# A change to a kernel

A Trainium2 kernel in Tile for eight cores. Each change is traced through the code before it is run; then its result is given, and at the end why.

## The inputs

From the reference program:

~~~python
D_MODEL = 2048
BATCH = 1
SEQ = 1024
DEPTH = 1
D_MIX = D_MODEL
POOL_WIDTH = D_MIX // 2
N_POOL_GROUPS = 4
POOL_GROUP_WIDTH = POOL_WIDTH // N_POOL_GROUPS
POOL_WINDOWS = (2, 4, 8, 16)
ATTN_WIDTH = D_MIX - POOL_WIDTH
HEAD_DIM = 128
N_HEADS = ATTN_WIDTH // HEAD_DIM
N_KV_HEADS = 2
HEAD_GROUP = N_HEADS // N_KV_HEADS
IDX_HEADS = 16
IDX_DIM = 64
TOPK_MAX = 256
ATTN_BLOCK = 128
N_BUCKETS = 32
MAX_DISTANCE = 128
N_GROUPS = 4
EXPERTS_PER_GROUP = 8
N_EXPERTS = N_GROUPS * EXPERTS_PER_GROUP
TOPK_EXPERTS = 2
D_EXPERT = D_MODEL // 4
MOE_BLOCK = 128
EPS = 1e-6
NEG_INF = -1e30
P_IN = (POOL_WIDTH + N_HEADS * HEAD_DIM + 2 * N_KV_HEADS * HEAD_DIM
        + IDX_HEADS * IDX_DIM + IDX_DIM + IDX_HEADS)
kernel_name = "hybrid_pool_dsa_hmoe_block"
_drawn_inputs = setup_float32
def setup_float32(seed: int = 0) -> dict:
    key = jax.random.key(0)
    ks = jax.random.split(key, 20)
    f32 = jnp.float32
    nrm = lambda k, shape, sc: jax.random.normal(k, shape, f32) * sc
    return {
        "x": nrm(ks[0], (BATCH, SEQ, D_MODEL), 1.0),
        "c": nrm(ks[1], (BATCH, D_MODEL), 1.0),
        "w_ada": nrm(ks[2], (DEPTH, D_MODEL, 6 * D_MODEL), 0.5 * D_MODEL ** -0.5),
        "b_ada": nrm(ks[3], (DEPTH, 6 * D_MODEL), 0.02),
        "g_mix": 1.0 + nrm(ks[4], (DEPTH, D_MODEL), 0.05),
        "w_in": nrm(ks[5], (DEPTH, D_MODEL, P_IN), D_MODEL ** -0.5),
        "w_pool": nrm(ks[6], (DEPTH, N_POOL_GROUPS, POOL_GROUP_WIDTH, POOL_GROUP_WIDTH), POOL_GROUP_WIDTH ** -0.5),
        "pool_scale": 1.0 + nrm(ks[7], (DEPTH, POOL_WIDTH), 0.1),
        "rel_bias": nrm(ks[8], (N_BUCKETS, N_HEADS), 0.5),
        "w_out": nrm(ks[9], (DEPTH, D_MIX, D_MODEL), D_MIX ** -0.5),
        "g_ffn": 1.0 + nrm(ks[10], (DEPTH, D_MODEL), 0.05),
        "w_group": nrm(ks[11], (DEPTH, D_MODEL, N_GROUPS), D_MODEL ** -0.5),
        "b_group": nrm(ks[12], (DEPTH, N_GROUPS), 0.01),
        "w_router": nrm(ks[13], (DEPTH, D_MODEL, N_EXPERTS), D_MODEL ** -0.5),
        "b_router": nrm(ks[14], (DEPTH, N_EXPERTS), 0.01),
        "w_gate": nrm(ks[15], (DEPTH, N_EXPERTS, D_MODEL, D_EXPERT), D_MODEL ** -0.5),
        "w_up": nrm(ks[16], (DEPTH, N_EXPERTS, D_MODEL, D_EXPERT), D_MODEL ** -0.5),
        "w_down": nrm(ks[17], (DEPTH, N_EXPERTS, D_EXPERT, D_MODEL), D_EXPERT ** -0.5),
        "g_final": 1.0 + nrm(ks[18], (D_MODEL,), 0.05),
    }
def setup_float32(seed=0):
    import zlib
    import numpy as np
    out = dict(_drawn_inputs(seed))
    spreads = {}
    factors = {'g_mix': 3.957, 'rel_bias': 4.409, 'g_ffn': 3.101, 'b_group': 8.0, 'b_router': 8.0}
    for name, (base, spread) in spreads.items():
        noise = np.random.default_rng([zlib.crc32(name.encode()), seed]).standard_normal(out[name].shape)
        drawn = base * np.exp(spread * noise) if base else spread * noise
        out[name] = __import__('jax').numpy.asarray(drawn.astype(out[name].dtype))
    for name, factor in factors.items():
        out[name] = (out[name] * factor).astype(out[name].dtype)
    return out
def setup_inputs():
    return {k: jnp.asarray(v).astype(jnp.bfloat16) for k, v in setup_float32(0).items()}
~~~

## The kernel

This version passes the check below. Parts that the changes do not touch are left out, as marked.

~~~python
import math
from contextlib import ExitStack
import numpy as np
import ml_dtypes
import concourse.bass as bass
from concourse import mybir
from concourse.libnrt import (
    PhysicalAddress,
    get_dma_mask_from_physical,
    logical_to_physical_core_id,
)
from concourse.kernels.custom_comms.mesh import (
# ... lines 13 to 15 left out
BF = mybir.dt.bfloat16
# ... lines 17 to 27 left out
NEG = -1e30
TOPK = 256
N_BISECT = 14
MP = [(0, 256), (256, 512), (768, 512), (1280, 512), (1792, 256)]
# ... lines 32 to 34 left out
def input_shard_spec():
    return {
        "x": (None, CORES, None),
        "c": (None, CORES),
        "w_ada": (None, CORES, None),
        "w_gate": (None, CORES, None, None),
        "w_up": (None, CORES, None, None),
# ... lines 42 to 48 stand in the diff
    b = np.where(d < 16, d, large)
    return (np.arange(32)[:, None] == b[None, :]).astype(bf16)
def _pool_tables():
    tab = np.zeros((8, 128, 4, 2, 128), np.float32)
    t = np.arange(128)
    for pid in range(8):
        for g, w in enumerate((2, 4, 8, 16)):
            cnt = np.minimum(128 * pid + t + 1, w).astype(np.float32)
            inv = (np.float32(1) / cnt).astype(np.float32)
            win = (t[:, None] <= t[None, :]) & (t[:, None] > t[None, :] - w)
            W = (win * inv[None, :] - np.eye(128, dtype=np.float32))[::-1]
            tab[pid, :, g, 0] = W
            if pid > 0:
                rel = -1 - np.arange(16)
                P = (rel[:, None] > t[None, :] - w) * inv[None, :]
                tab[pid, 16 * (pid - 1):16 * pid, g, 1] = P
    return tab.reshape(8, 128, 4 * 2 * 128).astype(np.float16)
def kernel(tc, ins, outs):
    with tc.manual_schedule(engines={mybir.EngineType.PE, mybir.EngineType.SP}):
        emit(tc, ins, outs)
def emit(tc, ins, outs):
    nc = tc.nc
    V, S, PE, G, SP = nc.vector, nc.scalar, nc.tensor, nc.gpsimd, nc.sync
# ... lines 72 to 76 left out
    d_oh = nc.inline_tensor(_bucket_onehot(), name="k_oh")
# ... lines 78 to 85 left out
    pid = nc.partition_id()
    def dbg(name, ap):
        if DBG is None:
            return
        t = nc.dram_tensor("dbg_" + name, list(ap.shape), ap.dtype)
        G.dma_start(out=t[:], in_=ap)
    def after(inst, *deps):
        for d in deps:
            tc.add_manual_dep(inst.ins, d.ins.name, mybir.DependencyInfo(
                mybir.DependencyClass.Sync, mybir.DependencyReason.DATA), reason="issue order")
        return inst
    with tc.sbuf_pool(name="w", bufs=5) as wp, tc.sbuf_pool(name="p", bufs=1) as pool, ExitStack() as late, \
            tc.psum_pool(name="ps", bufs=2) as psb, tc.psum_pool(name="ps2", bufs=4) as pss, \
            tc.tile_pool(name="dr", bufs=1, space=bass.MemoryType.DRAM) as dr:
        def T(shape, dt, name, bufs=1, tag=None):
            return pool.tile(shape, dt, name=name, tag=tag or name, bufs=bufs)
# ... lines 102 to 105 left out
        def A1(shape, dt, name, bufs=1, tag=None):
            return pool1.tile(shape, dt, name=name, tag=tag or name, bufs=bufs)
        def A(shape, dt, name, bufs=1, tag=None):
            return cur[0].tile(shape, dt, name=name, tag=tag or name, bufs=bufs)
        def f4k(shape, dt, name):
            return A1(shape, dt, name, bufs=4, tag="f4k")
        def W(name, second=False):
            return wpools[1 if second else 0].tile([128, 8192], BF, name=name, tag="w")
        def PB(name, shape=(128, 1024), dt=F32):
            return psb.tile(list(shape), dt, name=name, tag="big")
        def PS(name, shape=(128, 512), dt=F32):
            return pss.tile(list(shape), dt, name=name, tag="sm")
# ... lines 118 to 136 left out
        S.dma_start(out=cT[:], in_=ins["c"][0].rearrange("(k p) -> p k", p=128), allow_slow_non_contiguous=True)
# ... lines 138 to 140 left out
        S.dma_start(out=pidc[:], in_=d_pid[bass.ds(pid, 1)].rearrange("o p f -> (o p) f"))
        identf, antif = pidc[:, 32:160], pidc[:, 160:288]
        bias_rows = T([128, 128], BF, "bias_rows")
        G.dma_start(out=bias_rows[0:96, :], in_=ins["b_ada"][0].rearrange("(r f) -> r f", f=128))
        G.dma_start(out=bias_rows[96:112, :], in_=ins["g_mix"][0].rearrange("(r f) -> r f", f=128))
        G.dma_start(out=bias_rows[112:128, :], in_=ins["g_ffn"][0].rearrange("(r f) -> r f", f=128))
        cb = T([128, 512], BF, "cb")
        S.dma_start(out=cb[:], in_=d_cbf[:])
        ident, J, triu_t, ones_t = (cb[:, i * 128:(i + 1) * 128] for i in range(4))
        wa = {}
        def load_ada(s, *deps):
# ... lines 152 to 154 left out
            for h in range(4):
                c0 = s * 4096 + h * 1024
# ... lines 157 to 165 left out
        V.tensor_copy(out=cf[:], in_=cT[:])
        ce = T([128, 2], F32, "ce")
        V.tensor_scalar(out=ce[:], in0=cf[:], scalar1=-1.0, scalar2=80.0, op0=ALU.mult, op1=ALU.min)
        S.activation(out=ce[:], in_=ce[:], func=ACT.Exp)
        V.tensor_scalar(out=ce[:], in0=ce[:], scalar1=1.0, scalar2=None, op0=ALU.add)
        V.reciprocal(out=ce[:], in_=ce[:])
        sil = T([128, 2], F32, "sil")
        V.tensor_tensor(out=sil[:], in0=cf[:], in1=ce[:], op=ALU.mult)
        silb = T([128, 2, 2], BF, "silb")
        V.tensor_copy(out=silb[:, :, 0], in_=sil[:])
        V.tensor_tensor(out=silb[:, :, 1], in0=sil[:], in1=silb[:, :, 0], op=ALU.subtract)
        modT = T([128, 96], F32, "modT")
        def mod_section(slot0, nslots, mid=None):
# ... lines 179 to 191 left out
            c0 = slot0 * 32
# ... lines 193 to 221 left out
        S.activation(out=xn, in_=xb[:], func=ACT.Square, accum_out=ss1[:])
# ... lines 223 to 238 left out
        V.scalar_tensor_tensor(out=a1[:], in0=modT[:, 16:32], scalar=1.0, in1=bT[:, 96:112], op0=ALU.add, op1=ALU.mult)
# ... lines 240 to 254 left out
        def proj_steps(ps, wv, n, act_t, cut=16, cs=slice(None)):
# ... lines 256 to 295 left out
        for _ in range(16):
            next(c0_steps)
        psB = proj(wB_t[:], 80, "psB")
        kif = A1([128, 144], F32, "kif")
        kif_i = S.copy(out=kif[:, 0:64], in_=psB[:, 0:64])
        S.copy(out=kif[:, 64:144], in_=psB[:, 0:80])
        wi = kif[:, 128:144]
        for _ in range(8):
            next(c0_steps)
        psKi = PS("psKi", (128, 128))
        PE.transpose(psKi[:], kif[:, 0:128], antif)
        payi = A1([128, 256], BF, "payi")
        S.copy(out=payi[:, 0:128], in_=psKi[:])
        V.tensor_tensor(out=payi[:, 128:256], in0=psKi[:], in1=payi[:, 0:128], op=ALU.subtract)
        kvi = A1([128, 8, 256], BF, "kvi", tag="kvi")
# ... lines 311 to 318 stand in the diff
        after(G.dma_start(out=poolw[:].rearrange("p a b c -> p (a b c)"),
                          in_=d_pool[bass.ds(pid, 1)].rearrange("o p f -> (o p) f")), kif_i)
        wpool = A1([128, 4, 2, 256], BF, "wpool")
        after(G.dma_start(out=wpool[:], in_=ins["w_pool"][0].rearrange("g (k p) d -> p g k d", p=128)), kif_i)
        psc_r = T([8, 128], BF, "psc_r")
        after(G.dma_start(out=psc_r[:], in_=ins["pool_scale"][0].rearrange("(r f) -> r f", f=128)), kif_i)
        wr = T([128, 16, 36], BF, "wr")
        after(G.dma_start(out=wr[:, :, 0:4], in_=ins["w_group"][0].rearrange("(k p) n -> p k n", p=128),
                          allow_slow_non_contiguous=True), kif_i)
        after(G.dma_start(out=wr[:, :, 4:36], in_=ins["w_router"][0].rearrange("(k p) n -> p k n", p=128),
                          allow_slow_non_contiguous=True), kif_i)
        rbb = T([128, 36], BF, "rbb")
        after(G.dma_start(out=rbb[:, 0:4], in_=ins["b_group"][0:1, :].to_broadcast([128, 4])), kif_i)
        after(G.dma_start(out=rbb[:, 4:36], in_=ins["b_router"][0:1, :].to_broadcast([128, 32])), kif_i)
        qin = f4k([128, 16, 2, 64], BF, "qin")
        qiT = A1([128, 16, 128], BF, "qiT")
        def qi_evac(ps, half):
# ... lines 336 to 348 left out
        S.activation(out=awi[:], in_=wi, func=ACT.Abs)
        S.activation(out=swi[:], in_=wi, func=ACT.Sign)
# ... lines 351 to 354 left out
        G.tensor_tensor(out=h16[:], in0=hhi[:], in1=hlo[:], op=ALU.add)
# ... lines 356 to 362 left out
        def kv_exchange(pay, vhl, kf):
            psV = PS("psV")
            PE.matmul(psV[:], lhsT=J, rhs=vhl[:], start=True, stop=True)
            S.copy(out=pay[:, 512:1024], in_=psV[:])
# ... lines 367 to 369 left out
            kT = f4k([128, 256], F32, "kT")
            payv = pay[:, 0:512].rearrange("p (a two b) -> p a two b", a=2, two=2)
            S.copy(out=payv[:, :, 0, :], in_=psK[:].rearrange("p (a b) -> p a b", a=2))
            S.copy(out=kT[:], in_=psK[:])
            G.tensor_tensor(out=payv[:, :, 1, :], in0=kT[:].rearrange("p (a b) -> p a b", a=2), in1=payv[:, :, 0, :],
                            op=ALU.subtract)
            tile_mesh_allgather_device(tc, kvt[:], pay[:], "R p f -> S p R f", replica_groups=RG, stream="kvt")
        def work():
            psA = PS("psA")
            yield from proj_steps(psA, wA, 512, (hhi, hlo))
            pay = A1([128, 1024], BF, "pay")
            kf = f4k([128, 512], F32, "kf")
            S.copy(out=kf[:], in_=psA[:])
# ... lines 383 to 394 stand in the diff
                for m, _ in enumerate(proj_steps(ps, wG[half], 512, (h16,))):
                    if half == 0 and m == 12:
                        kv_exchange(pay, vhl, kf)
                    yield
                S.copy(out=u16[:, half * 512:(half + 1) * 512], in_=ps[:])
            tile_mesh_allgather_device(tc, halo[:], u16[0:16], "R p f -> S (R p) f", replica_groups=RG, stream="halo")
            qf = f4k([128, 1024], F32, "qf")
            for half in range(2):
# ... lines 403 to 411 stand in the diff
                    PE.transpose(ps[:, j * 128:(j + 1) * 128], qf[:, (q + j) * 128:(q + j + 1) * 128], identf)
                hv = qhi[:, q:q + 4, :].rearrange("p a b -> p (a b)")
# ... lines 414 to 433 stand in the diff
            V.tensor_tensor(out=wrs[:, 1], in0=wrf[:], in1=wrs[:, 0], op=ALU.subtract)
            V.tensor_copy(out=g2b[:, 0], in_=modT[:, 80:96])
            V.tensor_tensor(out=g2b[:, 1], in0=modT[:, 80:96], in1=g2b[:, 0], op=ALU.subtract)
            shb = T([128, 2, 16], BF, "shb")
            V.tensor_copy(out=shb[:, 0], in_=sh2)
            V.tensor_tensor(out=shb[:, 1], in0=sh2, in1=shb[:, 0], op=ALU.subtract)
            psc_l = PS("ps_lgc", (128, 36))
            for i in range(2):
                for k in range(16):
# ... lines 443 to 453 stand in the diff
            for _ in range(n):
                if next(filler, 0) == 0:
                    return False
            return True
        psC1 = PS("psC1")
        c1_steps = proj_steps(psC1, wC[1], 512, (hhi, hlo))
        for n, _ in enumerate(c1_steps):
# ... lines 461 to 463 left out
        score = A1([128, 1024], F32, "score")
        keyf = f4k([128, 1024], F32, "keyf")
        G.iota(keyf[:], pattern=[[1, 1024]], base=0, channel_multiplier=0, allow_small_or_imprecise_dtypes=True)
        for h in range(16):
            if h == 3:
                qi_transposes(1)
            ps = PB(f"ps_sc{h}")
# ... lines 471 to 475 left out
            rl = f4k([128, 1024], F32, f"rl{h}")
            S.activation(out=rl[:], in_=ps[:], func=ACT.Relu, scale=awi[:, h:h + 1])
            if h == 0:
                V.tensor_scalar(out=score[:], in0=rl[:], scalar1=swi[:, 0:1], scalar2=None, op0=ALU.mult)
            else:
                V.scalar_tensor_tensor(out=score[:], in0=rl[:], scalar=swi[:, h:h + 1], in1=score[:],
# ... lines 482 to 488 stand in the diff
            V.tensor_reduce(out=lo_t[:], in_=score[:], axis=X, op=ALU.min)
            V.tensor_scalar(out=keyf[:], in0=keyf[:], scalar1=pidc[:, 0:1], scalar2=NEG, op0=ALU.is_gt, op1=ALU.mult)
            V.tensor_tensor(out=score[:], in0=score[:], in1=keyf[:], op=ALU.add)
            V.tensor_reduce(out=hi_t[:], in_=score[:], axis=X, op=ALU.max)
            cntj = f4k([128, 1024], F32, "cntj")
# ... lines 494 to 497 left out
            V.tensor_tensor(out=hi_t[:], in0=hi_t[:], in1=lo_t[:], op=ALU.subtract)
            V.tensor_scalar(out=wid[:], in0=pidc[:, 2:3 + N_BISECT], scalar1=hi_t[:], scalar2=None, op0=ALU.mult)
            V.tensor_tensor(out=mid[:], in0=lo_t[:], in1=wid[:, 0:1], op=ALU.add)
            yield
            for it in range(N_BISECT):
                w1 = wid[:, it + 1:it + 2]
                V.tensor_scalar(out=cntj[:], in0=score[:], scalar1=mid[:], scalar2=0.0, op0=ALU.is_ge, op1=ALU.add,
# ... lines 505 to 510 left out
            V.tensor_scalar(out=cntj[:], in0=score[:], scalar1=mid[:], scalar2=0.0, op0=ALU.is_ge, op1=ALU.add,
                            accum_out=cnt[:])
            low = f4k([128, 1024], F32, "low")
            V.scalar_tensor_tensor(out=low[:], in0=cntj[:], scalar=2 * NEG, in1=score[:], op0=ALU.mult, op1=ALU.add)
# ... lines 515 to 517 left out
            for j in range(8):
                V.memset(idx8[:, j:j + 1], float(TOPK - 1 - j))
            e8 = T([128, 8], F32, "e8")
            thr = T([128, 1], F32, "thr")
            last_cnt = V.tensor_scalar(out=cnt[:], in0=cnt[:], scalar1=float(TOPK - 8), scalar2=None, op0=ALU.max)
            V.tensor_scalar(out=e8[:], in0=idx8[:], scalar1=cnt[:], scalar2=None, op0=ALU.is_equal)
            V.tensor_tensor(out=e8[:], in0=e8[:], in1=m8[:], op=ALU.mult)
            V.tensor_reduce(out=thr[:], in_=e8[:], axis=X, op=ALU.add)
            few = T([128, 1], F32, "few")
# ... lines 527 to 533 stand in the diff
            next(tk_steps, None)
# ... lines 535 to 541 stand in the diff
        psc = T([128, 8], F32, "psc")
        V.tensor_copy(out=psc[:], in_=psP[:])
        pth = A1([128, 8, 128], F16, "pth", tag="qiT")
        def pool_windows():
            for half in range(2):
                ps = PS(f"ps_pool{half}")
                for j in range(4):
                    ct = half * 4 + j
                    g = ct // 2
                    o = ps[:, j * 128:(j + 1) * 128]
                    cs = slice(ct * 128, ct * 128 + 128)
                    PE.matmul(o, lhsT=u16[:, cs], rhs=poolw[:, g, 0, :], start=True, stop=False)
                    PE.matmul(o, lhsT=halo[:, cs], rhs=poolw[:, g, 1, :], start=False, stop=True)
                S.copy(out=pth[:, half * 4:half * 4 + 4, :].rearrange("p a b -> p (a b)"), in_=ps[:])
        def pool_project():
            for half in range(2):
                ps = PS(f"ps_wp{half}")
                for j in range(4):
                    ct = half * 4 + j
# ... lines 561 to 565 left out
                for j in range(4):
                    V.tensor_scalar(out=mix[:, half * 4 + j, :], in0=ps[:, j * 128:(j + 1) * 128],
                                    scalar1=psc[:, half * 4 + j:half * 4 + j + 1], scalar2=None, op0=ALU.mult)
        of = A([128, 1024], F32, "of")
        ident16 = T([128, 128], F16, "ident16")
# ... lines 571 to 579 stand in the diff
                kh.append(kvt[:, 4 * b:4 * b + 4, g * 256:g * 256 + 128])
                kl.append(kvt[:, 4 * b:4 * b + 4, g * 256 + 128:g * 256 + 256])
            o = [ps[:, b * 512:(b + 1) * 512] for b in range(2)]
            for b in range(2):
                PE.matmul(o[b], lhsT=qhi[:, h, :], rhs=kh[b], start=True, stop=False)
# ... lines 585 to 591 stand in the diff
            S.activation(out=P[:], in_=ps[:], func=ACT.Exp, scale=-1.0, bias=nm[:], accum_out=sm[:])
            V.reciprocal(out=sm[:], in_=sm[:])
            return P, sm
        def att_pt(h, P):
            pt = PS(f"pt{h}", (128, 1024), F16)
            for j in range(8):
                PE.transpose(pt[:, j * 128:(j + 1) * 128], P[:, j * 128:(j + 1) * 128], ident16[:])
            ph = A([128, 8, 128], F16, f"ph{h}", tag="ph", bufs=2)
            phf = ph[:].rearrange("p a b -> p (a b)")
            S.copy(out=phf[:, 0:384], in_=pt[:, 0:384])
# ... lines 602 to 626 left out
        wpools.append(late.enter_context(tc.sbuf_pool(name="w2", bufs=3, side="right", reuse_waits="tile")))
        wx, wts = {}, {}
        def load_w(name, e, second, *deps):
# ... lines 630 to 632 left out
            bulk2(v, ins[name][0, e].rearrange("(k p) n -> p k n", p=128), n, first=deps)
# ... lines 634 to 639 left out
            phs[h - 1] = att_pt(h - 1, Ps[h - 1][0])
            if h == 6:
                o_transpose(0)
        att_pv(6, phs[6], Ps[6][1])
        phs[7] = att_pt(7, Ps[7][0])
# ... lines 645 to 656 stand in the diff
        nmm = [0]
        psr = PS("psr", (128, 36))
        def x1_transposes(k0, n):
            pt = PS(f"ps_x1T{k0}")
            c = slice(0, n * 128)
            for j in range(n):
                PE.transpose(pt[:, j * 128:(j + 1) * 128], x1[:, (k0 + j) * 128:(k0 + j + 1) * 128], identf)
            th = A([128, 4, 128], BF, f"th{k0}", tag="th", bufs=2)
            tl = A([128, 4, 128], BF, f"tl{k0}", tag="tl", bufs=2)
            thf = th[:].rearrange("p a b -> p (a b)")
            S.copy(out=thf[:, c], in_=pt[:, c])
            V.tensor_tensor(out=tl[:].rearrange("p a b -> p (a b)")[:, c], in0=pt[:, c], in1=thf[:, c], op=ALU.subtract)
            return th, tl
        def router_mm(k0, n, tt):
            th, tl = tt
            for l_, w_ in ((th, 0), (th, 1), (tl, 0)):
                for j in range(n):
                    PE.matmul(psr[:], lhsT=l_[:, j, :], rhs=wrs[:, w_, k0 + j, :], start=(nmm[0] == 0),
                              stop=(nmm[0] == 47))
                    nmm[0] += 1
        def residual(ps, c0, n, i):
            cs = slice(c0, c0 + n)
            V.tensor_tensor(out=x1[:, cs], in0=ps[:, 0:n], in1=gt1b[:, cs], op=ALU.mult)
            V.tensor_tensor(out=x1[:, cs], in0=x1[:, cs], in1=xb[:, cs], op=ALU.add)
            sq = A([128, 512], BF, f"sq{i}", tag="y", bufs=5)
            S.activation(out=sq[:, 0:n], in_=x1[:, cs], func=ACT.Square, accum_out=ss2[:, i:i + 1])
# ... lines 683 to 688 stand in the diff
            c0 = q * 512 + o
            ps = PS(f"ps_wo{i}")
            for m, _ in enumerate(proj_steps(ps, wouts[q], n, (mix,), 16, slice(o, o + n))):
                if i == 0 and m == 5:
# ... lines 693 to 698 stand in the diff
                    router_mm(*prev, tt)
            residual(ps, c0, n, i)
            prev = (c0 // 128, n // 128)
            if o + n == 512:
                cs = slice(q * 512, (q + 1) * 512)
                if q < 3:
                    G.tensor_copy(out=x1b[:, cs], in_=x1[:, cs])
                else:
                    G.tensor_copy(out=x1b[:, c0 - o:c0], in_=x1[:, c0 - o:c0])
                    S.copy(out=x1b[:, c0:c0 + n], in_=x1[:, c0:c0 + n])
                if q < 3:
                    send_rows(q)
        dbg("x1", x1[:])
        router_mm(*prev, x1_transposes(*prev))
# ... lines 713 to 723 stand in the diff
        r2 = rsqrt(sst[:], "2")
        lg = T([128, 36], F32, "lg")
        V.scalar_tensor_tensor(out=lg[:], in0=psr[:], scalar=r2[:], in1=lgc[:], op0=ALU.mult, op1=ALU.add)
        gm = T([128, 1], F32, "gm")
        V.tensor_reduce(out=gm[:], in_=lg[:, 0:4], axis=X, op=ALU.max, negate=True)
        ohn = T([128, 4], F32, "ohn")
        V.tensor_scalar(out=ohn[:], in0=lg[:, 0:4], scalar1=gm[:], scalar2=0.0, op0=ALU.add, op1=ALU.is_lt)
        elm = T([128, 4, 8], F32, "elm")
        V.scalar_tensor_tensor(out=elm[:], in0=ohn[:].unsqueeze(2).to_broadcast([128, 4, 8]), scalar=NEG,
                               in1=lg[:, 4:36].rearrange("p (g e) -> p g e", g=4), op0=ALU.mult, op1=ALU.add)
        elmf = elm[:].rearrange("p g e -> p (g e)")
        e_top = T([128, 8], F32, "e_top")
        V.max(out=e_top[:], in_=elmf)
        sel = T([128, 32], BF, "sel")
        V.tensor_scalar(out=sel[:], in0=elmf, scalar1=e_top[:, 1:2], scalar2=None, op0=ALU.is_ge)
# ... lines 739 to 747 left out
        pg = T([128, 1], F32, "pg")
        S.activation(out=gex[:], in_=lg[:, 0:4], func=ACT.Exp, bias=gm[:], accum_out=pg[:])
        ge_e = T([128, 32], F32, "ge_e")
        e2 = T([128, 1], F32, "e2")
        S.activation(out=e2[:], in_=e_top[:, 1:2], func=ACT.Exp, bias=nm1[:])
        S.activation(out=ge_e[:], in_=elmf, func=ACT.Exp, bias=nm1[:])
        V.tensor_scalar(out=e2[:], in0=e2[:], scalar1=1.0, scalar2=pg[:], op0=ALU.add, op1=ALU.mult)
        V.reciprocal(out=e2[:], in_=e2[:])
        gates = T([128, 8, 5], F32, "gates")
        V.tensor_copy(out=gates[:, :, 4:5], in_=r2[:].unsqueeze(1).to_broadcast([128, 8, 1]))
        gates_i = V.scalar_tensor_tensor(out=gates[:, :, 0:4], in0=ge_e[:].rearrange("p (a b) -> p a b", a=8), scalar=e2[:],
                               in1=sel[:].rearrange("p (a b) -> p a b", a=8), op0=ALU.mult, op1=ALU.mult)
# ... lines 760 to 765 left out
        wu2_steps = bulk2_steps(wx["w_up", 2], ins["w_up"][0, 2].rearrange("(k p) n -> p k n", p=128), 16,
                                each=(gdeps.pop(0) for _ in range(3)))
        next(wu2_steps)
        next(wu2_steps)
        prow = pidc[:, 1:2]
        slot_i = T([128, 128], I32, "slot_i")
        G.iota(slot_i[:], pattern=[[1, 128]], base=1, channel_multiplier=0)
        slotf = T([128, 128], BF, "slotf")
        G.tensor_copy(out=slotf[:], in_=slot_i[:])
        if CAP < 128:
# ... lines 776 to 782 stand in the diff
            si = V.tensor_tensor(out=scan[i + 1][:, 4:12, :], in0=scan[i][:, 4:12, :], in1=scan[i][:, k:k + 8, :], op=ALU.add)
        psd = PS("psd", (128, 32))
        mskf = msk.rearrange("p a b -> p (a b)")
        PE.matmul(psd[:], lhsT=triu_t, rhs=mskf, start=True, stop=False)
        PE.matmul(psd[:], lhsT=ones_t, rhs=scan[3][:, 4:12, :].rearrange("p a b -> p (a b)"), start=False, stop=True)
# ... lines 788 to 791 left out
        V.scalar_tensor_tensor(out=posf, in0=psd[:], scalar=1.0, in1=mskf, op0=ALU.add, op1=ALU.mult)
        G.tensor_copy(out=info[:, :, :, 2], in_=gall)
        G.tensor_tensor(out=info[:, :, :, 3], in0=gall, in1=info[:, :, :, 2], op=ALU.subtract)
        r2s = gall5[:, :, 4:5].to_broadcast([128, 8, 4])
        G.tensor_copy(out=info[:, :, :, 4], in_=r2s)
        info_i = G.tensor_tensor(out=info[:, :, :, 5], in0=r2s, in1=info[:, :, :, 4], op=ALU.subtract)
# ... lines 798 to 801 left out
        def overflow(bigs, small):
# ... lines 803 to 806 left out
            xg, oneh = sv(0, 2048), sv(4096, 1024).rearrange("p (b s) -> p b s", b=8)
# ... lines 808 to 812 left out
            oi = T([128, 4], F32, "oi")
            o_tok, o_dst = T([128, 1], U32, "o_tok"), T([128, 1], U32, "o_dst")
            o_t, o_e = T([128, 1], F32, "o_t"), T([128, 1], F32, "o_e")
            wv16 = [b_.rearrange("p (k n) -> p k n", k=16) for b_ in bigs]
            wv4 = bigs[0].rearrange("p (k n) -> p k n", k=4)
            with tc.If(most > CAP):
                with tc.For_i(0, 4, 1) as e:
                    V.tensor_copy(out=posr[:].unsqueeze(2), in_=pos[:, :, bass.ds(e, 1)])
                    V.tensor_copy(out=o_inf[:].unsqueeze(2), in_=info[:, :, bass.ds(e, 1), :])
                    n_e = nc.values_load(cnt_i[:, bass.ds(e, 1)], engines=engines, min_val=0, max_val=1024)
                    with tc.For_i(CAP, n_e, CAP):
                        V.tensor_scalar(out=posr[:], in0=posr[:], scalar1=float(CAP), scalar2=None, op0=ALU.subtract)
                        G.dma_start(out=wv16[0], in_=ins["w_gate"][0, bass.ds(e, 1)].rearrange("o (k p) n -> p (o k) n", p=128))
                        for b in range(8):
                            V.tensor_scalar(out=oneh[:, b, :], in0=slotf[:], scalar1=posr[:, b:b + 1], scalar2=None,
                                            op0=ALU.is_equal)
                        ps = PS("ps_oi", (128, 6))
                        for b in range(8):
# ... lines 831 to 842 stand in the diff
                        for q in range(0, 16, 8):
                            pt = PS(f"ps_ox{q}", (128, 1024), BF)
                            for j in range(8):
                                PE.transpose(pt[:, j * 128:(j + 1) * 128], xg[:, (q + j) * 128:(q + j + 1) * 128], ident)
                            for j in range(8):
                                V.tensor_scalar(out=ht[:, q + j, :], in0=pt[:, j * 128:(j + 1) * 128],
                                                scalar1=a2[:, q + j:q + j + 1], scalar2=sh2[:, q + j:q + j + 1],
                                                op0=ALU.mult, op1=ALU.add)
                        for i in range(2):
# ... lines 852 to 854 left out
                            if i == 0:
                                S.activation(out=sg, in_=ps[:], func=ACT.Silu)
                                G.dma_start(out=wv4, in_=ins["w_down"][0, bass.ds(e, 1)].rearrange("o (k p) n -> p (o k) n", p=128))
                            else:
                                V.tensor_tensor(out=at, in0=ps[:], in1=sg, op=ALU.mult)
# ... lines 860 to 863 left out
                        for q, (c0, n) in enumerate(MP):
# ... lines 865 to 868 left out
                            V.scalar_tensor_tensor(out=ys[q], in0=ps[:, 0:n], scalar=oi[:, 1:2],
                                                   in1=gt2b[:, c0:c0 + n], op0=ALU.mult, op1=ALU.mult)
                            G.indirect_dma_start(out=d_T[q][:], out_offset=bass.IndirectOffsetOnAxis(ap=o_dst[:, 0:1], axis=0),
                                                 in_=ys[q], in_offset=None, compute_op=ALU.add)
        def dispatch(e, *deps):
            oneh = A([128, 8, 128], BF, f"oneh{e}", tag="oneh", bufs=2)
            for b in range(8):
                oi = V.tensor_scalar(out=oneh[:, b, :], in0=slotf[:], scalar1=pos[:, b, e:e + 1], scalar2=None,
                                     op0=ALU.is_equal)
                if b == 0:
                    after(oi, *deps)
            ps = PS(f"ps_inf{e}", (128, 6))
            ps2 = PS(f"ps_rg{e}", (128, 4)) if e == 0 else ps[:, 2:6]
            for c in ((slice(0, 2), slice(2, 6)) if e == 0 else (slice(0, 6),)):
                for b in range(8):
                    PE.matmul(ps2[:] if c.start else ps[:, c], lhsT=oneh[:, b, :], rhs=info[:, b, e, c], start=(b == 0),
                              stop=(b == 7))
                if c.start == 0:
# ... lines 887 to 907 stand in the diff
            xg, rst = d[0], d[3]
            if e == 0:
                V.tensor_scalar(out=xg[:], in0=xg[:], scalar1=rst, scalar2=None, op0=ALU.mult)
            else:
                after(S.mul(out=xg[:], in_=xg[:], mul=rst), ht_last[e - 1])
            ht = A([128, 16, 128], BF, f"ht{e}", tag="ht", bufs=2)
            for q in range(0, 16, 8):
                ps = PS(f"ps_xg{e}_{q}", (128, 1024), BF)
                for j in range(8):
                    PE.transpose(ps[:, j * 128:(j + 1) * 128], xg[:, (q + j) * 128:(q + j + 1) * 128], ident)
                for j in range(8):
                    k = q + j
                    o, i_ = ht[:, k, :], ps[:, j * 128:(j + 1) * 128]
                    if q == 0:
                        ht_last[e] = S.activation(out=o, in_=i_, func=ACT.Identity, scale=a2[:, k:k + 1], bias=sh2[:, k:k + 1])
# ... lines 923 to 949 left out
        def down(e, q, ps=None, fs=range(4)):
            wd, dst_u, gat = wx["w_down", e], disp[e][1], disp[e][2]
            c0, n = MP[q]
# ... lines 953 to 996 left out
        for _ in downs(2):
# ... lines 998 to 1005 left out
        for q in downs(3):
            c0, n = MP[q]
# ... lines 1008 to 1013 left out
        for q, (c0, n) in enumerate(MP):
            cs = slice(c0, c0 + n)
# ... lines 1016 to 1022 left out
        V.tensor_reduce(out=sst3[:], in_=ss3[:], axis=X, op=ALU.add)
# ... lines 1024 to 1028 left out
        for cs in cols:
            V.scalar_tensor_tensor(out=fin[:, cs], in0=x2[:, cs], scalar=r3[:], in1=gfb[:, cs], op0=ALU.mult, op1=ALU.mult)
        with tc.collective(replica_groups=RG, shared_outs=every, sems=5, stream="out") as cc:
            for arm in tc.SwitchCoreId([mybir.EngineType.Pool, mybir.EngineType.SP]):
# ... lines 1033 to 1035 left out
                for q in range(5):
                    cc.remote_dma(every[q][:, rank, :], fin[:, cols[q]], remote_sem=cc.sems[q],
                                  pid=to.pnc, routing_id=to.rid,
# ... lines 1039 to 1046 left out
~~~

## The check

Each version is built for the chip and then run in the instruction-level simulator with its race detector on. The run must end, and the outputs must be finite and agree with the reference within bounds. A version can fail by a data race, a semaphore race, a deadlock, NaN or inf, wrong values, a read of memory that it has not written, or a refusal by the build. The simulator fills memory that was never written with NaN and refuses most reads of bytes that still belong to an earlier tile. Tile gives a tile its slot at its first write; tiles of one tag take their slots in the order in which the code first writes them, while other ready work may be reordered; a deadlock over slots is found when the kernel is built.

## Change 1, to the kernel above

~~~diff
--- before.py
+++ after.py
@@ -42,7 +42,7 @@
         "w_down": (None, CORES, None, None),
     }
 def _bucket_onehot():
-    d = np.maximum(1023 - np.arange(2048), 0)
+    d = np.maximum(255 - np.arange(384), 0)
     rf = np.maximum(d, 1).astype(np.float32)
     large = 16 + (np.log(rf / np.float32(16)) / np.float32(math.log(8.0)) * np.float32(16)).astype(np.int32)
     large = np.minimum(large, 31)
@@ -311,8 +311,10 @@
         tile_mesh_allgather_device(tc, kvi[:], payi[:], "R p f -> S p R f", replica_groups=RG, stream="kvi")
         for _ in c0_steps:
             pass
-        oh = A1([32, 1152], BF, "oh", tag="oh")
-        after(G.dma_start(out=oh[:], in_=d_oh[:, bass.ds(896 - 128 * pid, 1152)]), kif_i)
+        oh = A1([32, 384], BF, "ohb")
+        after(G.dma_start(out=oh[:], in_=d_oh[:]), kif_i)
+        farb = T([128, 8], BF, "farb")
+        after(G.dma_start(out=farb[:], in_=ins["rel_bias"][31:32, :].to_broadcast([128, 8])), kif_i)
         relb = T([32, 8], BF, "relb")
         after(G.dma_start(out=relb[:], in_=ins["rel_bias"][:]), kif_i)
         poolw = A1([128, 4, 2, 128], F16, "poolw")
@@ -383,12 +385,14 @@
             vhl = f4k([128, 512], BF, "vhl")
             S.copy(out=vhl[:, 0:256], in_=psA[:, 256:512])
             G.tensor_tensor(out=vhl[:, 256:512], in0=kf[:, 256:512], in1=vhl[:, 0:256], op=ALU.subtract)
-            gbias = f4k([8, 1152], BF, "gbias")
-            for q in range(3):
-                pg = PS(f"ps_gb{q}")
-                PE.matmul(pg[0:8, 0:384], lhsT=relb[:], rhs=oh[:, q * 384:(q + 1) * 384], start=True, stop=True)
-                S.copy(out=gbias[:, q * 384:(q + 1) * 384], in_=pg[0:8, 0:384])
+            gbias = f4k([8, 384], BF, "gbias")
+            pg = PS("ps_gb")
+            PE.matmul(pg[0:8, 0:384], lhsT=relb[:], rhs=oh[:], start=True, stop=True)
+            S.copy(out=gbias[:], in_=pg[0:8, 0:384])
             G.dma_start(out=d_g[:], in_=gbias[:])
+            G.tensor_copy(out=far[:], in_=farb[:])
+            base = d_g[0:1, 0:1]
+            G.dma_start(out=near[:], in_=bass.AP(base.tensor, base.offset, [[1, 128], [384, 8], [1, 256]]))
             yield
             for half in range(2):
                 ps = PS(f"psG{half}")
@@ -403,9 +407,9 @@
                 ps = PS(f"psE{half}")
                 yield from proj_steps(ps, wE[half], 512, (hhi, hlo))
                 S.mul(out=qf[:, half * 512:(half + 1) * 512], in_=ps[:], mul=float(128 ** -0.5))
-                for _ in range(3 if half == 0 else 0):
-                    next(m1)
-                    yield
+            for _ in range(3):
+                next(m1)
+                yield
             for q in range(0, 8, 4):
                 ps = PS(f"psqT{q}")
                 for j in range(4):
@@ -414,20 +418,24 @@
                 S.copy(out=hv, in_=ps[:])
                 lo_of(qlo[:, q:q + 4, :].rearrange("p a b -> p (a b)"), ps[:], hv, f"qf{q}")
                 yield
-        d_g = dr.tile([8, 1152], BF, name="d_g")
+        d_g = dr.tile([8, 384], BF, name="d_g")
+        far = T([128, 8], F32, "far")
+        near = A([128, 8, 256], BF, "near")
         a2 = T([128, 16], F32, "a2")
         sh2 = modT[:, 48:64]
-        d_gt = dr.tile([1, 2048], F32, name="d_gt")
+        g1b = T([128, 2, 16], BF, "g1b")
+        def row_over_partitions(ps, hl, k0, n):
+            for j in range(n):
+                for i in range(2):
+                    PE.matmul(ps[:, j * 128:(j + 1) * 128], lhsT=hl[:, i, k0 + j:k0 + j + 1].to_broadcast([128, 128]),
+                              rhs=ident, start=(i == 0), stop=(i == 1))
         g2b = T([128, 2, 16], BF, "g2b")
         wrs = T([128, 2, 16, 36], BF, "wrs")
         lgc = T([128, 36], F32, "lgc")
         def late_mod():
             V.scalar_tensor_tensor(out=a2[:], in0=modT[:, 64:80], scalar=1.0, in1=bT[:, 112:128], op0=ALU.add, op1=ALU.mult)
-            psg = PS("ps_gt", (16, 128))
-            PE.transpose(psg[:], modT[:, 32:48], identf)
-            gtr = T([16, 128], F32, "gtr")
-            V.tensor_copy(out=gtr[:], in_=psg[:])
-            G.dma_start(out=d_gt[0].rearrange("(r f) -> r f", f=128), in_=gtr[:])
+            V.tensor_copy(out=g1b[:, 0], in_=modT[:, 32:48])
+            V.tensor_tensor(out=g1b[:, 1], in0=modT[:, 32:48], in1=g1b[:, 0], op=ALU.subtract)
             wrf = f4k([128, 16, 36], F32, "wrf")
             V.tensor_tensor(out=wrf[:], in0=wr[:], in1=a2[:].unsqueeze(2).to_broadcast([128, 16, 36]), op=ALU.mult)
             S.copy(out=wrs[:, 0], in_=wrf[:])
@@ -443,11 +451,6 @@
                     PE.matmul(psc_l[:], lhsT=shb[:, i, k:k + 1].to_broadcast([128, 128]), rhs=wr[:, k, :],
                               start=(i == 0 and k == 0), stop=(i == 1 and k == 15))
             V.tensor_tensor(out=lgc[:], in0=psc_l[:], in1=rbb[:], op=ALU.add)
-        def load_bias(h):
-            t = A([128, 1024], BF, f"bnat{h}", tag="bnat", bufs=2)
-            base = d_g[h:h + 1, 0:1]
-            G.dma_start(out=t[:], in_=bass.AP(base.tensor, base.offset, [[1, 128], [1, 1024]]))
-            return t
         m1 = mod_section(1, 2)
         filler = work()
         def fill(n):
@@ -482,7 +485,9 @@
                                        op0=ALU.mult, op1=ALU.add)
             fill(1)
         dbg("score", score[:])
-        M = A([128, 1024], BF, "M")
+        Mp = A([128, 1152], BF, "M")
+        G.memset(Mp[:, 0:128], 0.0)
+        M = Mp[:, 128:1152]
         def top_k():
             hi_t = T([128, 1], F32, "hi_t")
             lo_t = T([128, 1], F32, "lo_t")
@@ -527,7 +532,7 @@
             after(V.tensor_scalar(out=few[:], in0=pidc[:, 0:1], scalar1=float(TOPK), scalar2=NEG / 2, op0=ALU.is_lt,
                                   op1=ALU.mult), last_cnt)
             V.tensor_scalar(out=thr[:], in0=thr[:], scalar1=few[:], scalar2=NEG / 2, op0=ALU.add, op1=ALU.max)
-            V.tensor_scalar(out=M[:], in0=score[:], scalar1=thr[:], scalar2=NEG, op0=ALU.is_lt, op1=ALU.mult)
+            V.tensor_scalar(out=M, in0=score[:], scalar1=thr[:], scalar2=NEG, op0=ALU.is_lt, op1=ALU.mult)
         tk_steps = top_k()
         more = True
         while more:
@@ -535,7 +540,7 @@
             more = fill(7)
         for _ in tk_steps:
             pass
-        dbg("M", M[:])
+        dbg("M", M)
         mix = T([128, 16, 128], F16, "mix")
         psP = PS("ps_psc", (128, 8), BF)
         PE.transpose(psP[:], psc_r[:], ident[0:8, 0:8])
@@ -571,9 +576,12 @@
         G.tensor_copy(out=ident16[:], in_=identf)
         def att_scores(h):
             g = h // 4
-            bnat = load_bias(h)
-            bm = A([128, 1024], BF, f"bm{h}", tag="bm", bufs=2)
-            (V if h < 2 else G).tensor_tensor(out=bm[:], in0=bnat[:], in1=M[:], op=ALU.add)
+            eng = V if h < 2 else G
+            bmp = A([128, 1152], BF, f"bm{h}", tag="bm", bufs=2)
+            bm = bmp[:, 128:1152]
+            near_keys = bass.ds(128 * pid, 256)
+            eng.tensor_scalar(out=bm, in0=M, scalar1=far[:, h:h + 1], scalar2=None, op0=ALU.add)
+            eng.tensor_tensor(out=bmp[:, near_keys], in0=near[:, h, :], in1=Mp[:, near_keys], op=ALU.add)
             ps = PB(f"ps_s{h}")
             kh, kl = [], []
             for b in range(2):
@@ -585,7 +593,7 @@
                 PE.matmul(o[b], lhsT=qhi[:, h, :], rhs=kl[b], start=False, stop=False)
                 PE.matmul(o[b], lhsT=qlo[:, h, :], rhs=kh[b], start=False, stop=True)
             nm = T([128, 1], F32, f"nm{h}", tag="nm", bufs=2)
-            V.tensor_tensor_reduce(out=ps[:], in0=ps[:], in1=bm[:], scale=-1.0, scalar=3e38, op0=ALU.add, op1=ALU.min,
+            V.tensor_tensor_reduce(out=ps[:], in0=ps[:], in1=bm, scale=-1.0, scalar=3e38, op0=ALU.add, op1=ALU.min,
                                    accum_out=nm[:])
             P = A([128, 1024], F16, f"P{h}", tag="P", bufs=2)
             sm = T([128, 1], F32, f"sm{h}", tag="smx", bufs=2)
@@ -645,12 +653,14 @@
         dbg("of", of[:])
         ph2.close()
         cur[0] = late.enter_context(tc.sbuf_pool(name="pb", bufs=1, reuse_waits="tile"))
-        gt1b = A([128, 2048], F32, "gt1b", tag="gtb")
-        G.dma_start(out=gt1b[:], in_=d_gt[0:1, :].to_broadcast([128, 2048]))
         x1 = A([128, 2048], F32, "x1")
         x1b = A([128, 2048], BF, "x1b")
         ss2 = T([128, 5], F32, "ss2")
         d_xn = dr.tile([1024, 2048], BF, name="d_xn")
+        xgs = {}
+        for i in range(2):
+            xgs[i] = A([128, 2048], BF, f"xg{i}", tag="xg", bufs=2)
+            G.memset(xgs[i][:], 0.0)
         load_w("w_gate", 1, False)
         load_w("w_up", 1, False)
         load_w("w_gate", 2, False)
@@ -683,6 +693,7 @@
         def send_rows(q):
             cs = slice(q * 512, (q + 1) * 512)
             tile_mesh_allgather_device(tc, d_xn[:, cs], x1b[:, cs], "R p c -> S (R p) c", replica_groups=RG, stream=f"xn{q}")
+        gt1b = A([128, 2048], F32, 'gt1b', tag='gtb')
         pieces = [(0, 0, 512), (1, 0, 512), (2, 0, 512), (3, 0, 256), (3, 256, 256)]
         prev = None
         for i, (q, o, n) in enumerate(pieces):
@@ -693,6 +704,10 @@
                     att_pv(7, phs[7], Ps[7][1])
                 if i == 0 and m == 11:
                     o_transpose(4)
+                    for j in range(2):
+                        gps = PB(f"gt1_{j}")
+                        row_over_partitions(gps, g1b, 8 * j, 8)
+                        S.copy(out=gt1b[:, j * 1024:(j + 1) * 1024], in_=gps[:])
                 if i and m == (8 if n == 512 else 14):
                     tt = x1_transposes(*prev)
                 if i and m == (14 if n == 512 else 15):
@@ -713,11 +728,7 @@
         gt2b = A([128, 2048], F32, "gt2b", tag="gtb")
         for q in range(4):
             ps = PS(f"ps_gt2{q}")
-            for j in range(4):
-                for i in range(2):
-                    PE.matmul(ps[:, j * 128:(j + 1) * 128],
-                              lhsT=g2b[:, i, 4 * q + j:4 * q + j + 1].to_broadcast([128, 128]), rhs=ident,
-                              start=(i == 0), stop=(i == 1))
+            row_over_partitions(ps, g2b, 4 * q, 4)
             S.copy(out=gt2b[:, q * 512:(q + 1) * 512], in_=ps[:])
         sst = T([128, 1], F32, "sst")
         V.tensor_reduce(out=sst[:], in_=ss2[:], axis=X, op=ALU.add)
@@ -776,7 +787,7 @@
             G.memset(slotf[:, CAP:], -4096.0)
         info = T([128, 8, 4, 6], BF, "info")
         for b in range(8):
-            G.memset(info[:, b, :, 1], float(128 * b))
+            G.memset(info[:, b, :, 1], float(128 * b - 4096))
         G.tensor_copy(out=info[:, :, :, 0], in_=prow.unsqueeze(2).to_broadcast([128, 8, 4]))
         for i in range(3):
             k = 4 - (1 << i)
@@ -831,12 +842,15 @@
                             PE.matmul(ps[:], lhsT=oneh[:, b, :], rhs=o_inf[:, b, :], start=(b == 0), stop=(b == 7))
                         V.tensor_reduce(out=oi[:, 0:3], in_=ps[:].rearrange("p (a two) -> p a two", two=2), axis=X,
                                         op=ALU.add)
-                        V.tensor_copy(out=o_tok[:], in_=oi[:, 0:1])
-                        V.tensor_scalar(out=o_e[:], in0=oi[:, 1:2], scalar1=0.0, scalar2=None, op0=ALU.is_equal)
-                        V.scalar_tensor_tensor(out=o_t[:], in0=prow, scalar=1024.0, in1=o_e[:], op0=ALU.add, op1=ALU.mult)
-                        V.tensor_tensor(out=o_dst[:], in0=o_t[:], in1=oi[:, 0:1], op=ALU.add)
+                        V.tensor_scalar(out=o_tok[:], in0=oi[:, 0:1], scalar1=4096.0, scalar2=None, op0=ALU.add)
+                        V.tensor_scalar(out=o_e[:], in0=oi[:, 0:1], scalar1=0.0, scalar2=None, op0=ALU.is_equal)
+                        V.scalar_tensor_tensor(out=o_t[:], in0=prow, scalar=-3072.0, in1=o_e[:], op0=ALU.add, op1=ALU.mult)
+                        V.scalar_tensor_tensor(out=o_dst[:], in0=o_t[:], scalar=4096.0, in1=oi[:, 0:1], op0=ALU.add,
+                                               op1=ALU.add)
+                        G.memset(xg, 0.0)
                         gi = G.indirect_dma_start(out=xg, out_offset=None, in_=d_xn[:],
-                                                  in_offset=bass.IndirectOffsetOnAxis(ap=o_tok[:, 0:1], axis=0))
+                                                  in_offset=bass.IndirectOffsetOnAxis(ap=o_tok[:, 0:1], axis=0),
+                                                  bounds_check=1023, oob_is_err=False)
                         after(G.dma_start(out=wv16[1], in_=ins["w_up"][0, bass.ds(e, 1)].rearrange(
                             "o (k p) n -> p (o k) n", p=128)), gi)
                         V.tensor_scalar(out=xg, in0=xg, scalar1=oi[:, 2:3], scalar2=None, op0=ALU.mult)
@@ -887,21 +901,22 @@
                     tokf = T([128, 1], F32, f"tokf{e}", tag="tokf", bufs=4)
                     V.tensor_reduce(out=tokf[:], in_=ps[:, 0:2], axis=X, op=ALU.add)
                     tok_u = T([128, 1], U32, f"toku{e}", tag="toku", bufs=4)
-                    V.tensor_copy(out=tok_u[:], in_=tokf[:])
-                    xg = A([128, 2048], BF, f"xg{e}", tag="xg", bufs=2)
+                    V.tensor_scalar(out=tok_u[:], in0=tokf[:], scalar1=4096.0, scalar2=None, op0=ALU.add)
+                    xg = xgs.pop(e, None) or A([128, 2048], BF, f"xg{e}", tag="xg", bufs=2)
                     gi = G.indirect_dma_start(out=xg[:], out_offset=None, in_=d_xn[:],
-                                              in_offset=bass.IndirectOffsetOnAxis(ap=tok_u[:, 0:1], axis=0))
+                                              in_offset=bass.IndirectOffsetOnAxis(ap=tok_u[:, 0:1], axis=0),
+                                              bounds_check=1023, oob_is_err=False)
                     if e == 0:
                         after(gi, info_i)
             inf = T([128, 2], F32, f"inf{e}", tag="inf", bufs=4)
             V.tensor_reduce(out=inf[:], in_=ps2[:, 0:4].rearrange("p (a two) -> p a two", two=2), axis=X, op=ALU.add)
             gat, rst = inf[:, 0:1], inf[:, 1:2]
             emp = T([128, 1], F32, f"emp{e}", tag="emp", bufs=2)
-            V.tensor_scalar(out=emp[:], in0=gat, scalar1=0.0, scalar2=None, op0=ALU.is_equal)
+            V.tensor_scalar(out=emp[:], in0=tokf[:], scalar1=0.0, scalar2=None, op0=ALU.is_equal)
             dst = T([128, 1], F32, f"dst{e}", tag="dst", bufs=2)
-            V.scalar_tensor_tensor(out=dst[:], in0=prow, scalar=1024.0, in1=emp[:], op0=ALU.add, op1=ALU.mult)
+            V.scalar_tensor_tensor(out=dst[:], in0=prow, scalar=-3072.0, in1=emp[:], op0=ALU.add, op1=ALU.mult)
             dst_u = T([128, 1], U32, f"dstu{e}", tag="dstu", bufs=4)
-            di = V.tensor_tensor(out=dst_u[:], in0=dst[:], in1=tokf[:], op=ALU.add)
+            di = V.scalar_tensor_tensor(out=dst_u[:], in0=dst[:], scalar=4096.0, in1=tokf[:], op0=ALU.add, op1=ALU.add)
             return xg, dst_u, gat, rst, gi, di
         ht_last = {}
         def gather(e, d):
~~~

### Trace

1. Hunks in order.
- `_bucket_onehot`: table of 384 distances instead of 2048.
- `oh` becomes `[32, 384]` with tag `ohb`; new `farb` holds row 31 of `rel_bias`.
- `work()`: `gbias` `[8, 384]`, one `ps_gb`, new writes of `far` and `near`; the three `next(m1)` move behind both `psE` halves.
- `d_g` shrinks; `far`, `near`, `g1b`, `row_over_partitions` are new; `d_gt` and `load_bias` go.
- `M` becomes a view of padded `Mp`; `att_scores` builds `bm` from a far column and a 256-key window.
- `gt1b` comes from PE through two `PB` tiles at piece 0, `m == 11`.
- `xgs[0]`, `xgs[1]` are zeroed early; tag `xg`, bufs 2.
- `info` column 1 is biased by -4096; overflow and `dispatch` compute token 4096 for empty slots, and the gathers get `bounds_check=1023, oob_is_err=False`.

2. Does the near window name the right distances? Row entry i has distance 255 - i. `[[1, 128], [384, 8], [1, 256]]` gives near[p, h, c] distance 255 - p - c. Padded column 128*pid + c is key 128*pid - 128 + c. The old table gave distance 127 + 128*pid - p - key, which becomes 255 - p - c. They match. The last address is 127 + 7*384 + 255 = 3070, inside 3072 elements.

3. Is the far bias right outside the window? The nearest earlier key is 128*pid - 129, at distance 129 for p = 127. There 16 + 16*ln(129/16)/ln 8 exceeds 32, clipped to 31, the row `farb` loads. Later keys are future keys: their score has `NEG` added, `thr` is at least `NEG / 2`, so M is -1e30 and the bias does not matter. For pid 0 the window is columns 0 to 255 and reads the pad set by `G.memset(Mp[:, 0:128], 0.0)`; for pid 7 it is 896 to 1151, inside 1152. Values close.

4. Are the new score operands legal and written? `far` is a `[128, 1]` F32 scalar slice, and `near` and `Mp` are SBUF tiles starting at partition 0, so VectorE's quadrant hazard does not arise and GpSimd touches no PSUM. `far` comes from `farb`, `near` from `d_g`, both inside `work()`, which the `fill` loop drains before attention. The full-width write and the window write of `bm` are on one engine and touch the same tile, which the dependency tracking covers; the reader follows both. A runtime offset on VectorE also occurs in `pos[:, :, bass.ds(e, 1)]`. How `pid` reaches that engine's registers is not printed.

5. Can moving `next(m1)` stall PE? PE keeps code order, so the second `psE` half now precedes three steps of `mod_section(1, 2)`. Both take weights from tag `w`. The number of steps and yields is unchanged. The load order of `wE[1]` against the ada tiles is in lines left out, so no cycle can be shown or excluded; the printed lines show none.

6. Does `row_over_partitions` accumulate properly? For j = 0, i = 0 starts columns 0 to 127, and i = 1 adds to them. j = 1 starts columns 128 to 255. The Trainium skill's PSUM page says a start clears bits over the bank but not data, so a finished group survives. j = 3 ends at 512, and j = 4 begins the next bank. No group stays open across another. The result is g1b at slot k0 + j, hence modT slot 32 + 8j + jj, as the old row order had.

7. Is `gt1b` ready for `residual`? The copies are issued at m = 11 of piece 0, and `residual(ps, c0, n, i)` follows that loop. `g1b` is set in `late_mod`, where the removed transpose read the same modT columns. The two `gps` fill the two `big` slots, each released by its S.copy; the printed attention users of that tag, `ps_s{h}`, have been consumed by the exponentials. `gt2b` reuses tag `gtb` after the last residual read. This closes.

8. Space. `bnat` frees 2 * 2048 = 4096 bytes and `near` takes 4096; `Mp` adds 256 and two `bm` add 512. `gtr` falls by 512; small tiles add about 112. `xg` had two buffers before. The total cannot be formed from the printed lines; growth in one pool is 768 bytes.

9. Token arithmetic. Filled slot, block 3, row 5: info gives 5 and 384 - 4096 = -3712, exact in bf16 as a multiple of 128. tokf = -3707; adding 4096 gives 389. emp = 0, and dst = 389. Empty slot: the one-hot column is zero, tokf = 0, tok_u = 4096, emp = 1, and dst = row - 3072 + 4096 = row + 1024, the spare row as before. All correct. `tokf` is set for every e because each e has a slice starting at 0.

10. What does the gather leave in an empty row? Before, empty slots used token 0, so all 128 rows of `xg` were written. Now token 4096 exceeds 1023, and `oob_is_err=False` makes the row be skipped. Who writes it? For e = 0 and 1 the tile comes from `xgs`, and `G.memset(xgs[i][:], 0.0)` wrote every row under that tile's own name. Those two close. The overflow path also closes, with `G.memset(xg, 0.0)` ahead of its gather.

11. Trip e = 2: `xgs.pop(2, None)` is None, so `A([128, 2048], BF, "xg2", tag="xg", bufs=2)` makes a new tile. Two slots exist, so `xg2` takes a slot that belonged to `xg0` or `xg1`, and `xg3` the other. The new tile's only printed write before use is the gather, which skips empty rows. There are 1024 * 2 assignments over 32 experts, 64 on average for up to 128 slots, so empty rows are expected on some core for these experts.

12. Who reads them? `after(S.mul(out=xg[:], in_=xg[:], mul=rst), ht_last[e - 1])` reads all 128 partitions. In an empty row the bytes still hold xg0's or xg1's scaled data. As numbers they are finite, rst is 0 for an empty slot, and the row becomes zero, with its result going to a spare row. So neither NaN nor wrong values follow. But the check states that bytes still belonging to an earlier tile may not be read, and no write under the name `xg2` covers them. The question stays open only if a skipped row is credited as written because the gather names the whole tile; the printed lines give nothing that does so.

13. Weighing. The bias window, the gate broadcast and the token coding are right by hand. The moved `next(m1)` cannot be decided from what is printed. The fault found is the partially written `xg2`, then `xg3`, read in full by `S.mul`; the two early memsets cover only the first occupants of the two slots. The forecast is a refused read of an earlier tile's bytes at e = 2, with some doubt over how skipped rows are credited.

Verdict before the run: it reads memory that it has not written, or goes out of bounds (chance of passing: 42 in 100).

### Result

The version passed the check.

## Why change 1 passed

A near version was refused by the build:

~~~text
AssertionError: tensor_tensor: in0 and in1 cannot both be in PSUM; an instruction reads at most one non-scalar input from PSUM (copy one to SBUF first)
~~~

From that version to this one:

~~~diff
--- before.py
+++ after.py
@@ -687,5 +687,5 @@
         def residual(ps, c0, n, i):
             cs = slice(c0, c0 + n)
-            V.tensor_tensor(out=x1[:, cs], in0=ps[:, 0:n], in1=gt1p[c0 // 1024][:, c0 % 1024:c0 % 1024 + n], op=ALU.mult)
+            V.tensor_tensor(out=x1[:, cs], in0=ps[:, 0:n], in1=gt1b[:, cs], op=ALU.mult)
             V.tensor_tensor(out=x1[:, cs], in0=x1[:, cs], in1=xb[:, cs], op=ALU.add)
             sq = A([128, 512], BF, f"sq{i}", tag="y", bufs=5)
@@ -694,5 +694,5 @@
             cs = slice(q * 512, (q + 1) * 512)
             tile_mesh_allgather_device(tc, d_xn[:, cs], x1b[:, cs], "R p c -> S (R p) c", replica_groups=RG, stream=f"xn{q}")
-        gt1p = []
+        gt1b = A([128, 2048], F32, 'gt1b', tag='gtb')
         pieces = [(0, 0, 512), (1, 0, 512), (2, 0, 512), (3, 0, 256), (3, 256, 256)]
         prev = None
@@ -706,6 +706,7 @@
                     o_transpose(4)
                     for j in range(2):
-                        gt1p.append(PB(f"gt1_{j}"))
-                        row_over_partitions(gt1p[j], g1b, 8 * j, 8)
+                        gps = PB(f"gt1_{j}")
+                        row_over_partitions(gps, g1b, 8 * j, 8)
+                        S.copy(out=gt1b[:, j * 1024:(j + 1) * 1024], in_=gps[:])
                 if i and m == (8 if n == 512 else 14):
                     tt = x1_transposes(*prev)
@@ -725,5 +726,5 @@
         dbg("x1", x1[:])
         router_mm(*prev, x1_transposes(*prev))
-        gt2b = A([128, 2048], F32, "gt2b")
+        gt2b = A([128, 2048], F32, "gt2b", tag="gtb")
         for q in range(4):
             ps = PS(f"ps_gt2{q}")
~~~

The near version kept the broadcast gate in PSUM: `gt1p.append(PB(f"gt1_{j}"))`, and `residual` multiplied `ps[:, 0:n]` by `gt1p[c0 // 1024][...]`. Both tensor inputs of one VectorE instruction then lay in PSUM, and the build refused it. The message states the rule; the Trainium skill's PSUM page adds that the chip would read the second input as zeros and report no error.

In this version `S.copy(out=gt1b[:, j * 1024:(j + 1) * 1024], in_=gps[:])` moves each half to SBUF, so `in1=gt1b[:, cs]` leaves `ps` as the only PSUM input. Both copies are written at `m == 11` of piece 0, before the first `residual(ps, c0, n, i)`, and cover all 2048 columns.

The other risky place is the skipped gather rows. `bounds_check=1023, oob_is_err=False` drops token 4096, and `G.memset(xgs[i][:], 0.0)` fills both `xg` slots once. `xg2` and `xg3` get no memset, yet the run accepted them: likely the gather counts as a write of its whole output, and the slots hold finite earlier rows. An empty row has `rst` 0, becomes zero in `S.mul`, and goes to a spare row, `row + 1024`.

The trace in hindsight. Step 11 holds as read: the gather is the only printed write of the new tile before use, and it skips empty rows. The step that failed is in step 12: "no write under the name `xg2` covers them", from which step 13 forecast a refused read. Step 12 did name the other reading, that the gather is credited with the whole tile, but set it aside because the printed lines gave nothing for it. The pass contradicts the forecast. The printed code pointed the other way: only two tiles are zeroed, exactly the `bufs=2` of tag `xg`, and `xgs.pop(e, None) or A(...)` deliberately takes later tiles unzeroed. That fits memsets meant for the first occupants of the two slots, with later leftovers finite, as step 12 itself found.

Step 7 closed `gt1b` by timing and slots but did not ask in which memory `residual`'s two inputs lie, the very rule the near version broke. Step 4 called operands legal only for the bias.

Step 3's "exceeds 32" holds: 16 + 16*ln(129/16)/ln 8 is about 32.06, clipped to 31. Step 8's 768 bytes is 256 plus 512, as stated.

To carry over. When a change makes a VectorE operand on PE instead of loading it by DMA, check that it reaches SBUF before it meets another PSUM input. When a bounds-checked gather skips rows, ask separately whether the old bytes are finite and whether their rows are cancelled later.
